# A change to a kernel

A Trainium2 kernel in Tile for eight cores. Each change is traced through the code before it is run; then its result is given, and at the end why.

## The inputs

From the reference program:

~~~python
D_MODEL = 1024
BATCH = 1
SEQ = 512
DEPTH = 2
HEAD_DIM = 64
N_HEADS = D_MODEL // HEAD_DIM
D_MIX = N_HEADS * HEAD_DIM
GLA_HEADS = N_HEADS // 4
NSA_HEADS = N_HEADS // 2
NSA_KV_HEADS = NSA_HEADS // 4
RET_HEADS = N_HEADS - GLA_HEADS - NSA_HEADS
GLA_W = GLA_HEADS * HEAD_DIM
NSA_W = NSA_HEADS * HEAD_DIM
NSA_KV_W = NSA_KV_HEADS * HEAD_DIM
RET_W = RET_HEADS * HEAD_DIM
GLA_LOWRANK = 16
GLA_TAU = 16.0
CHUNK = 64
CMP_LEN = 32
CMP_STRIDE = 16
CMP_HIDDEN = 128
SLC_LEN = 64
SLC_TOPK = 16
WINDOW = 512
Q_BLOCK = 128
ROPE_THETA = 10000.0
D_FF = 2816
FFN_HALF = 0.5
NORM_EPS = 1e-6
NEG_INF = -1e30
FORCED_SCORE = 1e4
N_ADA = 9
IN_SIZES = (GLA_W, GLA_W, GLA_W, GLA_W, GLA_LOWRANK,
            NSA_W, NSA_KV_W, NSA_KV_W, NSA_KV_W, NSA_KV_W, NSA_KV_W, NSA_KV_W, 3 * NSA_HEADS,
            RET_W, RET_W, RET_W, RET_W)
IN_W = sum(IN_SIZES)
IN_SPLITS = tuple(int(s) for s in np.cumsum(IN_SIZES)[:-1])
kernel_name = 'hybrid_gla_nsa_retnet_macaron_adaln'
def setup_float32(seed: int = 0) -> dict:
    key = jax.random.key(0)
    ks = jax.random.split(key, 23)
    f32 = jnp.float32
    def nrm(k, shape, scale):
        return jax.random.normal(k, shape, f32) * scale
    L, D = DEPTH, D_MODEL
    cmp_in = CMP_LEN * HEAD_DIM
    return {
        'x': nrm(ks[0], (BATCH, SEQ, D), 1.0),
        'c': nrm(ks[1], (BATCH, D), 1.0),
        'w_ada': nrm(ks[2], (L, D, N_ADA * D), 0.5 * D ** -0.5),
        'b_ada': nrm(ks[3], (L, N_ADA * D), 0.02),
        'norm_g': 1.0 + nrm(ks[4], (L, 3, D), 0.05),
        'ffn1_in': nrm(ks[5], (L, D, 2 * D_FF), D ** -0.5),
        'ffn1_out': nrm(ks[6], (L, D_FF, D), D_FF ** -0.5),
        'w_in': nrm(ks[7], (L, D, IN_W), D ** -0.5),
        'gla_a2': nrm(ks[8], (L, GLA_LOWRANK, GLA_W), GLA_LOWRANK ** -0.5),
        'gla_a_bias': nrm(ks[9], (L, GLA_W), 0.1),
        'gla_norm_g': 1.0 + nrm(ks[10], (L, HEAD_DIM), 0.05),
        'nsa_pe_k': nrm(ks[11], (L, CMP_LEN, HEAD_DIM), 0.1),
        'nsa_pe_v': nrm(ks[12], (L, CMP_LEN, HEAD_DIM), 0.1),
        'nsa_w1_k': nrm(ks[13], (L, cmp_in, CMP_HIDDEN), cmp_in ** -0.5),
        'nsa_w2_k': nrm(ks[14], (L, CMP_HIDDEN, HEAD_DIM), CMP_HIDDEN ** -0.5),
        'nsa_w1_v': nrm(ks[15], (L, cmp_in, CMP_HIDDEN), cmp_in ** -0.5),
        'nsa_w2_v': nrm(ks[16], (L, CMP_HIDDEN, HEAD_DIM), CMP_HIDDEN ** -0.5),
        'nsa_gate_bias': nrm(ks[17], (L, 3 * NSA_HEADS), 0.1),
        'ret_norm_g': 1.0 + nrm(ks[18], (L, HEAD_DIM), 0.05),
        'w_out': nrm(ks[19], (L, D_MIX, D), D_MIX ** -0.5),
        'ffn2_in': nrm(ks[20], (L, D, 2 * D_FF), D ** -0.5),
        'ffn2_out': nrm(ks[21], (L, D_FF, D), D_FF ** -0.5),
        'final_norm_g': 1.0 + nrm(ks[22], (D,), 0.05),
    }
def setup_float32(seed=0):
    import zlib
    import numpy as np
    out = dict(_drawn_inputs(seed))
    spreads = {}
    factors = {'gla_a_bias': 8.0,
     'gla_norm_g': 7.096,
     'nsa_pe_k': 8.0,
     'nsa_pe_v': 6.659,
     'nsa_w1_k': 3.261,
     'nsa_w2_k': 3.159,
     'nsa_gate_bias': 8.0,
     'ret_norm_g': 7.678}
    for name, (base, spread) in spreads.items():
        noise = np.random.default_rng([zlib.crc32(name.encode()), seed]).standard_normal(out[name].shape)
        drawn = base * np.exp(spread * noise) if base else spread * noise
        out[name] = jnp.asarray(drawn.astype(out[name].dtype))
    for name, factor in factors.items():
        out[name] = (out[name] * factor).astype(out[name].dtype)
    return out
def setup_inputs():
    return {k: jnp.asarray(v).astype(jnp.bfloat16) for k, v in setup_float32(0).items()}
~~~

## The kernel

This version passes the check below. Parts that the changes do not touch are left out, as marked.

~~~python
import math
import numpy as np
import ml_dtypes
import concourse.tile as tile
from concourse import bass, mybir
BF = mybir.dt.bfloat16
F32 = mybir.dt.float32
ACT = mybir.ActivationFunctionType
ALU = mybir.AluOpType
AX = mybir.AxisListType.X
G8 = [list(range(8))]
PSUM = bass.MemoryType.PSUM
L, D, T = 2, 1024, 512
DFF = 2816
FS = DFF // 8
NP = 2
TP = T // NP
TO = TP // 8
NQ = TP // 128
NCH = TP // 64
NEG = -1e30
PACE = 700.0
DEPTH_Q = 3
EPS = 1e-6
AXES = ("core_a", "core_b", "hbm")
def input_shard_spec():
    return {
        "w_ada": (None, AXES, None),
        "c": (None, AXES),
        "ffn1_out": (None, AXES, None),
        "ffn2_out": (None, AXES, None),
    }
# ... lines 33 to 47 left out
    one, zero = np.ones_like(c64), np.zeros_like(s64)
# ... lines 49 to 75 left out
def kernel(tc, ins, outs):
    nc = tc.nc
    V, S, GP, PE, SP = nc.vector, nc.scalar, nc.gpsimd, nc.tensor, nc.sync
    out = outs[0].rearrange("b t d -> (b t) d")
    x_in = ins["x"].rearrange("b t d -> (b t) d")
    LO, HI = slice(0, 64), slice(64, 128)
    from contextlib import ExitStack
    cn = {k: nc.inline_tensor(v, name="cst_" + k) for k, v in _consts().items()}
    with ExitStack() as es:
        E = es.enter_context
# ... lines 86 to 89 left out
        fm = E(tc.tile_pool(name="fm", bufs=2, space=PSUM))
        mm = E(tc.tile_pool(name="mm", bufs=2, space=PSUM))
        tpp = E(tc.tile_pool(name="tp", bufs=2, space=PSUM))
        acp = E(tc.tile_pool(name="ac", bufs=2, space=PSUM))
        last = [None]
        DEP = mybir.DependencyInfo(mybir.DependencyClass.Sync, mybir.DependencyReason.DATA)
        pe_ns = [0.0]
        def mmul(out_, pace=True, **k):
            last[0] = PE.matmul(out_, **k)
            n = 1
            for d_ in out_.shape[1:]:
                n *= d_
            if pace:
                pe_ns[0] += max(25.0, n * 0.52)
            if pace and pe_ns[0] > PACE and pacing[0]:
                pe_ns[0] = 0.0
                held = last[0]
                pump()
                last[0] = held
            return last[0]
        def warm(dst, n):
            for _ in range(n):
                PE.matmul(dst, lhsT=ones[:], rhs=idle[:], start=True, stop=True)
        K = tc.keep_in_program_order
# ... lines 114 to 117 left out
        def pump(n=1):
            for _ in range(n):
                while loads:
                    f = loads.pop(0)
                    i = f()
                    if len(issued) >= DEPTH_Q:
                        tc.add_manual_dep(i.ins, issued[-DEPTH_Q].ins.name, DEP, reason="bounded loads in flight")
                    if gated[0] and last[0] is not None:
                        tc.add_manual_dep(i.ins, last[0].ins.name, DEP, reason="load paced by the matmuls")
                    if not f.small:
                        issued.append(i)
                        break
        def flush(tag):
            while any(f.tag == tag for f in loads):
                pump()
        def queue(tag, out_fn, src, small=False):
            def f():
                return SP.dma_start(out=out_fn(), in_=src)
            f.tag = tag
            f.small = small
            loads.append(f)
        def psfm(shape):
            return fm.tile(shape, F32, name="psfm", tag="fm")
        def big(p, shape):
            return psfm(shape) if p else psmm(shape)
        def psmm(shape, dt=F32):
            return mm.tile(shape, dt, name="psmm", tag="mm")
        def pstp(shape, dt=BF):
            return tpp.tile(shape, dt, name="pstp", tag="tp")
        def psex(shape):
            return acp.tile(shape, F32, name="psex", tag="ac")
        def psac(shape, dt=F32):
            return acp.tile(shape, dt, name="psac", tag="ac")
        def ctile(name, shape, dt, src, eng=None):
            t = cp.tile(shape, dt, name=name)
            (eng or SP).dma_start(out=t[:], in_=src)
            return t
        S.preload_act_table_set("natural_log_exp_and_others")
        ada0 = [wp.tile([128, 9 * 128], BF, name="wada", tag="wada", bufs=8) for _ in range(2)]
# ... lines 157 to 159 left out
        vs1 = cp.tile([128, 128], BF, name="vs1")
        vs2 = cp.tile([72, 128], BF, name="vs2")
        ba = ins["b_ada"].rearrange("l (r q) -> l r q", q=128)
        ident = ctile("ident", [128, 128], BF, cn["ident"][:, :], S)
        S.dma_start(out=vs1[0:72, :], in_=ba[0])
        S.dma_start(out=vs1[72:120, :], in_=ins["norm_g"].rearrange("l s (k q) -> (l s k) q", q=128))
        S.dma_start(out=vs1[120:128, :], in_=ins["final_norm_g"].rearrange("(k q) -> k q", q=128))
        S.dma_start(out=vs2[:, :], in_=ba[1])
# ... lines 168 to 171 left out
        for p in range(NP):
            xr_ = ap.tile([TO, 1024], BF, name="xraw", tag="fs")
            SP.dma_start(out=xr_[:], in_=x_in[bass.ds(pid * TO + p * TP, TO), :])
            xraw.append(xr_)
        ADA = [(0, 0, 16), (0, 16, 48), (0, 48, 72), (1, 0, 72)]
        wada = {}
        def load_ada(i):
            l, a, b = ADA[i]
            for s0 in range(a, b, 9):
                s1 = min(b, s0 + 9)
                def alloc(i=i, s0=s0, s1=s1):
                    t = wp.tile([128, 9 * 128], BF, name="wada", tag="wada", bufs=8)
                    wada[(i, s0)] = t
                    return t[:, 0:(s1 - s0) * 128]
                queue(("ada", i), alloc, ins["w_ada"][l, :, s0 * 128:s1 * 128])
        wada[(0, 0)], wada[(0, 9)] = ada0
        win, wout = {}, {}
        def load_ffn(l, w):
            nm = ("ffn1", "ffn2")[w]
            src = ins[nm + "_in"][l].rearrange("(k p) n -> p k n", p=128)
            def win_alloc(h, k):
                if (l, w) not in win:
                    win[(l, w)] = wp.tile([128, 8, 2 * FS], BF, name="win", tag="win")
                return win[(l, w)][:, k:k + 2, h * FS:(h + 1) * FS]
            def wout_alloc(i, n):
                if (l, w) not in wout:
                    wout[(l, w)] = wp.tile([128, 3, 1024], BF, name="wout", tag="wout")
                return wout[(l, w)][0:n, i, :]
# ... lines 200 to 210 left out
        def load_mix(l):
# ... lines 212 to 218 left out
            def t(nm):
                if nm not in tiles:
                    tiles[nm] = wp.tile(spec[nm][0], BF, name=nm, tag=nm, bufs=spec[nm][1])
                return tiles[nm]
            def q(nm, view, s_):
                queue(("mix", l), lambda: view(t(nm)), s_, small=nm not in ("wf", "wv", "w1", "wo"))
# ... lines 225 to 252 left out
        def sigmoid(dst, src):
            S.activation(dst, src, ACT.Exp, scale=-1.0)
            S.activation(dst, dst, ACT.Ln, bias=1.0)
            S.activation(dst, dst, ACT.Exp, scale=-1.0)
        ones = cp.tile([128, 128], BF, name="ones")
        idle = cp.tile([128, 256], BF, name="idle")
        V.memset(idle[:], 0.0)
        epsc = cp.tile([128, 1], F32, name="epsc")
        V.memset(epsc[:], EPS)
        V.memset(ones[:], 1.0 / 1024)
        csil = cp.tile([128, 2], F32, name="csil")
        sigmoid(csil[:, 0:1], ccol[:])
        cs = cp.tile([128, 1], BF, name="cs")
        V.tensor_tensor(cs[:], csil[:, 0:1], ccol[:], op=ALU.mult)
        vsT = cp.tile([128, 200], F32, name="vsT")
        pt = pstp([128, 200])
# ... lines 269 to 273 left out
        fing = vsT[:, 120:128]
        mod = [cp.tile([128, 72], F32, name=f"mod{l}") for l in range(L)]
        Am = [cp.tile([128, 3, 8], F32, name=f"Am{l}") for l in range(L)]
        Gm = [cp.tile([128, 3, 8], F32, name=f"Gm{l}") for l in range(L)]
        marks = {}
        ORDER = mybir.DependencyInfo(mybir.DependencyClass.NoSync, mybir.DependencyReason.DATA)
        def order(inst, key):
            if key in marks:
                tc.add_manual_dep(inst.ins, marks[key].ins.name, ORDER, reason="issue order")
        def emit_ada(i):
# ... lines 284 to 286 left out
            snd = cp.tile([128, n], F32, name=f"adas{i}")
            ps = psac([128, 72])
            for s0 in range(a, b, 9):
                t = wada[(i, s0)]
                for j in range(s0, min(b, s0 + 9)):
                    mi = PE.matmul(ps[:, j - a:j - a + 1], lhsT=t[:, (j - s0) * 128:(j - s0 + 1) * 128], rhs=cs[:], start=True, stop=True)
                    if i and j == a:
                        K(mi)
            cpi = V.tensor_copy(snd[:], ps[:, 0:n])
            if i:
                K(cpi)
            rcv = ap.tile([128, 8, 72], F32, name="adar", tag="adar", bufs=1)[:, :, 0:n]
# ... lines 299 to 301 left out
            m = mod[l]
            V.tensor_reduce(m[:, a:b], rcv.rearrange("p r j -> p j r"), axis=AX, op=ALU.add)
            V.tensor_tensor(m[:, a:b], m[:, a:b], vsT[:, bcol[l] + a:bcol[l] + b], op=ALU.add)
            for s in range(3):
                if a <= (3 * s + 1) * 8 < b:
                    V.scalar_tensor_tensor(Am[l][:, s, :], m[:, (3 * s + 1) * 8:(3 * s + 2) * 8], 1.0, gnorm(l, s),
                                           op0=ALU.add, op1=ALU.mult)
                if a <= (3 * s + 2) * 8 < b:
                    marks[("ada", i)] = V.tensor_scalar(Gm[l][:, s, :], m[:, (3 * s + 2) * 8:(3 * s + 3) * 8], 1.0 if s == 1 else 0.5,
                                    None, op0=ALU.mult)
        shift = lambda l, s: mod[l][:, 3 * s * 8:3 * s * 8 + 8]
        xres = []
        for p in range(NP):
            xt = cp.tile([128, 8, TO], F32, name=f"xres{p}")
            pt = pstp([128, 8, TO])
            for k in range(8):
                PE.transpose(pt[:, k, :], xraw[p][:, k * 128:(k + 1) * 128], ident[0:TO, 0:TO])
            V.tensor_copy(xt[:], pt[:])
            xres.append(xt)
        emit_ada(0)
        bc = lambda a: a.unsqueeze(2).to_broadcast([128, 8, TO])
        bk = lambda a: a.unsqueeze(1).to_broadcast([128, 8, TO])
        def rsqrt(v, shape, nm, scale=1.0):
            y = ap.tile(shape, F32, name=nm, tag=nm)
            S.activation(y[:], v, ACT.Ln, bias=epsc[0:shape[0]], scale=scale)
            S.activation(y[:], y[:], ACT.Exp, scale=-0.5)
            return y
        def rstd_of(p):
            sq = ap.tile([128, 8, TO], BF, name="sq", tag="sq")
            S.activation(sq[:], xres[p][:], ACT.Square)
            ps = psex([128, TO])
            for k in range(8):
                mmul(ps[:], lhsT=ones[:], rhs=sq[:, k, :], start=k == 0, stop=k == 7)
            return rsqrt(ps[:], [128, TO], "rs_")
        A, B = 0, 1
        def norm(l, s, p):
            xa = ap.tile([128, 8, TO], F32, name="xa", tag="xa")
            GP.tensor_tensor(xa[:], xres[p][:], bc(Am[l][:, s, :]), op=ALU.mult)
            r = rstd_of(p)
            V.tensor_tensor(xa[:], xa[:], bk(r[:]), op=ALU.mult)
            hs = ap.tile([128, 8, TO], BF, name="hs", tag="hs")
            V.tensor_tensor(hs[:], xa[:], bc(shift(l, s)), op=ALU.add)
            hg = ap.tile([128, 8, TP], BF, name=f"hg{p}", tag=f"hg{p}", bufs=1)
            with tc.collective(replica_groups=G8, shared_outs=[hg[:]], sems=1, stream=f"p{p}") as cc:
                inc = cc.remote_dma_broadcast_einops(hg[:], hs[:], remote_sem=cc.sems[0], repeat="R p k t -> S p k (R t)")
                cc.wait_inc(cc.sems[0], inc, acquire=[hg[:]])
            return hg
        v3 = lambda a: a.rearrange("p (r t) -> p r t", t=TO)
        def ffn(l, w, p, hg, behind=None, heat=0):
            s = 2 * w
            wi, wo = win[(l, w)], wout[(l, w)]
            act = ap.tile([128, 3, TP], BF, name="act", tag=f"act{p}")
            sizes = (128, 128, 96)
            parts = ((0, 2, 128), (2, 1, 96))
            ths = []
            for e, h, own in ((0, 0, 1), (1, 0, 1), (0, 1, 0), (1, 1, 1)):
                i0, m, n = parts[e]
                ps = big(p if own else 1 - p, [128, 2, TP])[0:n, 0:m, :]
                if e == 0 and h == 0:
                    warm(ps[:, 0, :], heat)
                for i in range(m):
                    c0 = h * FS + (i0 + i) * 128
                    for k in range(8):
                        mmul(ps[:, i, :], pace=h == 0 or not gated[0], lhsT=wi[:, k, c0:c0 + n], rhs=hg[:, k, :], start=k == 0, stop=k == 7)
                if h == 0:
                    th = ap.tile([128, 2, TP], F32, name="th", tag="th")[0:n, 0:m, :]
                    ths.append(th)
                    sigmoid(th, ps)
                    order(V.tensor_tensor(th, th, ps, op=ALU.mult), behind)
                else:
                    V.tensor_tensor(act[0:n, i0:i0 + m, :], ths[e], ps, op=ALU.mult)
                yield
            yss = [ap.tile([128, 8, 4, TO], BF, name="ys", tag=f"ys{h}") for h in range(2)]
            yrs = [ap.tile([128, 8, 4, TO], BF, name="yr", tag=f"yr{h}") for h in range(2)]
            fl = lambda a: a.rearrange("p r j t -> p r (j t)")
            def outp(ps, h, j2, j, i):
                n = sizes[i]
                mt = h * 4 + j2 * 2 + j
                mmul(ps[:, j, :], pace=not gated[0], lhsT=wo[0:n, i, mt * 128:(mt + 1) * 128], rhs=act[0:n, i, :], start=i == 0, stop=i == 2)
            def evac(ps, h, j2):
                S.copy(yss[h][:, :, j2 * 2:j2 * 2 + 2, :], ps[:].rearrange("p j (r t) -> p r j t", t=TO))
            incs = []
            pss = [big(q, [128, 2, TP]) for q in (1 - p, p)]
            for j2 in range(2):
                for i in range(2):
                    outp(pss[j2], 0, j2, 0, i)
            yield
            for j2 in range(2):
                outp(pss[j2], 0, j2, 0, 2)
                for i in range(3):
                    outp(pss[j2], 0, j2, 1, i)
                evac(pss[j2], 0, j2)
            yield
            with tc.collective(replica_groups=G8, shared_outs=[y[:] for y in yrs], sems=2, stream=f"p{p}") as cc:
                for h in range(2):
                    for j2 in range(2 * h):
                        ps = big((1 - p, p)[j2], [128, 2, TP])
                        for j in range(2):
                            for i in range(3):
                                outp(ps, 1, j2, j, i)
                        evac(ps, 1, j2)
                    incs.append(cc.remote_dma_broadcast_einops(fl(yrs[h][:]), fl(yss[h][:]), remote_sem=cc.sems[h], rearrange="R p S f -> S p R f"))
                for h in range(2):
                    cc.wait_inc(cc.sems[h], incs[h], acquire=[yrs[h][:]])
            yield
            for h in range(2):
                pa = psex([128, 4, TO])
                for r in range(8):
                    mmul(pa[:], pace=not gated[0], lhsT=ident[:], rhs=yrs[h][:, r, :, :], start=r == 0, stop=r == 7)
                update(l, s, p, pa, h * 4, 4)
            yield
        def update(l, s, p, ps, m0, n):
            u = ap.tile([128, 8, TO], F32, name="upd", tag="upd")
            V.tensor_tensor(u[:, 0:n, :], ps[:], Gm[l][:, s, m0:m0 + n].unsqueeze(2).to_broadcast([128, n, TO]), op=ALU.mult)
            V.tensor_tensor(xres[p][:, m0:m0 + n, :], xres[p][:, m0:m0 + n, :], u[:, 0:n, :], op=ALU.add)
        mc = {}
        def load_consts():
            def q(k, shape, dt, src):
                mc[k] = cp.tile(shape, dt, name=k)
                queue(("mix", 0), lambda: mc[k][:], src, small=True)
            for k in ("perm", "causal", "mask2"):
                q(k, [128, 128], BF, cn[k][:, :])
            for k in ("maskc", "validc"):
                q(k, [128, 4, 32], BF, cn[k][:, :, :])
            q("cos", [128, T], BF, cn["cos"][bass.ds(grp, 1), :, :].rearrange("o p t -> (o p) t"))
            q("sin", [128, T], BF, cn["sin"][bass.ds(grp, 1), :, :].rearrange("o p t -> (o p) t"))
            q("seg", [128, TP], F32, cn["seg"][:, :])
            q("vec", [128, 6], F32, cn["vec"][bass.ds(pid, 1), :, :].rearrange("o p t -> (o p) t"))
        mst = {}
        def compress_bias(l):
            w1 = mw[l]["w1"]
            d = mst[l]
            peT = d["peT"]
            pb = [pstp([128, 1], F32) for _ in range(2)]
            for i in range(32):
                for a, rows in ((0, LO), (1, HI)):
                    mmul(pb[a][:], lhsT=w1[rows, i, :], rhs=peT[rows, i:i + 1], start=i == 0, stop=i == 31)
            d["b0"] = pp.tile([128, 2], F32, name="b0")
            d["b0n"] = pp.tile([128, 2], F32, name="b0n")
            for a in range(2):
                V.tensor_copy(d["b0"][:, a:a + 1], pb[a][:])
            V.tensor_scalar(d["b0n"][:], d["b0"][:], -1.0, None, op0=ALU.mult)
        def mix_setup(l):
            wf, wv, w1, w2, wo, pe, a2, sv, gb, ngr = (mw[l][k] for k in ("wf", "wv", "w1", "w2", "wo", "pe", "a2", "sv", "gb", "ngr"))
            d = {}
            d["ksl"] = pp.tile([128, T], BF, name="ksl")
            d["kw"] = pp.tile([64, T], BF, name="kw")
            d["kvc"] = pp.tile([128, T], BF, name="kvc")
            d["vall"] = pp.tile([128, 4, 192], BF, name="vall")
            d["sh"] = pp.tile([128, 2, 32], BF, name="sh")
            d["kcT"] = pp.tile([64, 32], BF, name="kcT")
            d["St"] = pp.tile([128, 9, 64], F32, name="St")
            V.memset(d["St"][HI, 0, :], 0.0)
            mst[l] = d
        def mix(l, p, hg):
            wf, wv, w1, w2, wo, pe, a2, sv, gb, ngr = (mw[l][k] for k in ("wf", "wv", "w1", "w2", "wo", "pe", "a2", "sv", "gb", "ngr"))
            d = mst[l]
            sl = slice(p * TP, (p + 1) * TP)
            ksl, kw, kvc, vall, sh, kcT, St = (d[k] for k in ("ksl", "kw", "kvc", "vall", "sh", "kcT", "St"))
            ALLR = slice(0, 128)
            n0 = 0 if p == 0 else (p * TP) // 16 - 1
            n1 = ((p + 1) * TP) // 16 - 1
            NN, NC = n1 - n0, n1
            c64 = lambda a: a.rearrange("p (c i) -> p c i", i=64)
            b3 = lambda a: a.unsqueeze(2).to_broadcast([128, NQ, 64])
            ft = lambda nm: ap.tile([128, TP], F32, name=nm, tag=nm, bufs=2 if nm == "bb" else 1)
            bt = lambda nm: ap.tile([128, TP], BF, name=nm, tag=nm)
            nbig = [0]
            def wide(shape):
                nbig[0] += 1
                return big(nbig[0] % 2, shape)
            def proj(c0, n):
                ps = wide([128, TP])
                for k in range(8):
                    mmul(ps[0:n, :], lhsT=wf[:, k, c0:c0 + n], rhs=hg[:, k, :], start=k == 0, stop=k == 7)
                return ps
            def rot(raw, dst, rows):
                t1, t2 = bt("t1"), bt("t2")
                GP.tensor_tensor(t1[rows], raw[rows], mc["cos"][rows, sl], op=ALU.mult)
                V.tensor_tensor(t2[rows], raw[rows], mc["sin"][rows, sl], op=ALU.mult)
                pr = wide([128, TP])
                mmul(pr[rows], lhsT=mc["perm"][rows, rows], rhs=t2[rows, :], start=True, stop=False)
                mmul(pr[rows], lhsT=ident[rows, rows], rhs=t1[rows, :], start=False, stop=True)
                S.copy(dst, pr[rows])
            p2 = proj(384, 80)
            lrs = ap.tile([128, TP], BF, name="lrs", tag="lrs")
            S.copy(lrs[64:80], p2[64:80])
            raw2 = ap.tile([64, TP], BF, name="raw2", tag="raw2")
# ... lines 490 to 500 left out
            if p == A:
                d["ab"] = pp.tile([128, 1], F32, name="ab")
# ... lines 503 to 513 left out
            if p == A:
                pt = pstp([128, 32])
                K(PE.transpose(pt[:], pe[:], ident[0:32, 0:32]))
                d["peT"] = pp.tile([128, 32], BF, name="peT")
                S.copy(d["peT"][:], pt[:])
            p3 = proj(256, 128)
            V.tensor_copy(kvc[:, sl], p3[:])
            rot0 = bt("rot0")
            rot(raw0, rot0[:], ALLR)
            yield
            Eb = bt("Eb")
            Ei = bt("Ei")
            El = ap.tile([128, NCH], F32, name="El", tag="El")
            S.activation(Eb[HI], bb[HI], ACT.Exp)
            S.activation(Ei[HI], bb[HI], ACT.Exp, scale=-1.0)
            S.activation(El[HI].unsqueeze(2), c64(bb[HI, :])[:, :, 63:64], ACT.Exp)
            gl = ap.tile([128, NQ, 67], F32, name="gl", tag="gl")
            sg = ap.tile([128, NQ, 67], F32, name="sg", tag="sg")
            for b in range(NQ):
                pv = wide([128, 259])
                for k in range(8):
                    mmul(pv[:], lhsT=hg[:, k, b * 128:(b + 1) * 128], rhs=wv[:, k, :], start=k == 0, stop=k == 7)
                S.copy(vall[:, p * NQ + b, :], pv[:, 0:192])
                S.copy(gl[:, b, 0:64], pv[:, 192:256])
                V.tensor_tensor(gl[:, b, 64:67], pv[:, 256:259], gb[:], op=ALU.add)
                if b == 0:
                    rot(raw2, kw[:, sl], LO)
                    qd, kd, kd2 = bt("qd"), bt("kd"), bt("kd2")
                    V.tensor_tensor(kd[HI], ksl[HI, sl], Ei[HI], op=ALU.mult)
                    V.tensor_tensor(qd[HI], rot0[HI], Eb[HI], op=ALU.mult)
                    GP.tensor_tensor(c64(kd2[HI, :]), c64(kd[HI, :]), El[HI].unsqueeze(2).to_broadcast([64, NCH, 64]), op=ALU.mult)
                yield
            if p == A:
                compress_bias(l)
            kv16 = kvc[:].rearrange("p (n j) -> p j n", j=16)
            ph = [psac([128, NN]) for _ in range(2)]
            for i in range(32):
                for a, rows in ((0, LO), (1, HI)):
                    mmul(ph[a][:], lhsT=w1[rows, i, :], rhs=kv16[rows, i % 16, n0 + i // 16:n1 + i // 16], start=i == 0, stop=i == 31)
            th = ap.tile([128, 2 * NN], F32, name="thc", tag="thc")
            for a in range(2):
                S.activation(th[:, a * NN:(a + 1) * NN], ph[a][:], ACT.Exp, scale=-1.0, bias=d["b0n"][:, a:a + 1])
            S.activation(th[:], th[:], ACT.Ln, bias=1.0)
            S.activation(th[:], th[:], ACT.Exp, scale=-1.0)
            for a in range(2):
                V.scalar_tensor_tensor(sh[:, a, n0:n1], ph[a][:], d["b0"][:, a:a + 1], th[:, a * NN:(a + 1) * NN], op0=ALU.add, op1=ALU.mult)
            yield
            pk = pstp([128, NQ, 64])
            for b in range(NQ):
                PE.transpose(pk[:, b, :], kd2[HI, b * 128:(b + 1) * 128], ident[HI, HI])
            k2T = ap.tile([128, NQ, 64], BF, name="k2T", tag="k2T")
            S.copy(k2T[:], pk[:])
            pat = big(p, [128, TP])
            for b in range(NQ):
                bs = slice(b * 128, (b + 1) * 128)
                mmul(pat[:, bs], lhsT=kd[HI, bs], rhs=qd[HI, bs], start=True, stop=True)
            at = bt("at")
            V.tensor_tensor(at[:].rearrange("p (b i) -> p b i", i=128), pat[:].rearrange("p (b i) -> p b i", i=128),
                            mc["mask2"][:].unsqueeze(1).to_broadcast([128, NQ, 128]), op=ALU.mult)
            sums = ap.tile([128, NQ, 3], F32, name="sums", tag="sums")
            def scores(b, a, kk):
                gq = p * NQ + b
                bs = slice(b * 128, (b + 1) * 128)
                nk = gq + 1
                ps = big(p, [128, 512])
                if gq:
                    mmul(ps[:, 0:gq * 128], lhsT=rot0[LO, bs], rhs=kk[LO, 0:gq * 128], start=True, stop=True)
                mmul(ps[:, gq * 128:nk * 128], lhsT=rot0[LO, bs], rhs=kk[LO, gq * 128:nk * 128], start=True, stop=False)
                mmul(ps[:, gq * 128:nk * 128], lhsT=ident[:], rhs=mc["causal"][:], start=False, stop=True)
                nm = ap.tile([128, 1], F32, name="nm", tag="nm", bufs=4)
                V.tensor_reduce(nm[:], ps[:, 0:nk * 128], axis=AX, op=ALU.max, negate=True)
                pr = ap.tile([128, 256 * (p + 1)], BF, name="pr", tag=f"pr{p}", bufs=4)
                S.activation(pr[:, 0:nk * 128], ps[:, 0:nk * 128], ACT.Exp, bias=nm[:], accum_out=sums[:, b, 1 + a:2 + a])
                return pr
            def flip(b, a, pr, pT):
                nk = p * NQ + b + 1
                ptp = pstp([128, 512], F32)
                for k in range(nk):
                    ks_ = slice(k * 128, (k + 1) * 128)
                    mmul(ptp[:, ks_], lhsT=pr[:, ks_], rhs=dg[:, b, 1 + a, :], start=True, stop=True)
                if a:
                    S.copy(pT[:, a, 0:nk * 128], ptp[:, 0:nk * 128])
                else:
                    V.tensor_copy(pT[:, a, 0:nk * 128], ptp[:, 0:nk * 128])
            prs = {}
            prs[0, 0] = scores(0, 0, ksl)
            prs[0, 1] = scores(0, 1, kw)
            pk_ = pstp([64, NN], F32)
            mmul(pk_[:], lhsT=w2[:, 0, :], rhs=sh[:, 0, n0:n1], start=True, stop=True)
            S.copy(kcT[:, n0:n1], pk_[:])
            pv_ = pstp([32, 64], F32)
            mmul(pv_[0:NC], lhsT=sh[:, 1, 0:NC], rhs=w2[:, 1, :], start=True, stop=True)
            vcs = ap.tile([32, 64], BF, name="vcs", tag="vcs")
            S.copy(vcs[0:NC], pv_[0:NC])
            yield
            prs[1, 0] = scores(1, 0, ksl)
            sigmoid(sg[:], gl[:])
            psc = big(p, [128, NQ, 32])
            for b in range(NQ):
                bs = slice(b * 128, (b + 1) * 128)
                mmul(psc[:, b, 0:NC], lhsT=raw0[LO, bs], rhs=kcT[:, 0:NC], start=True, stop=False)
                mmul(psc[:, b, 0:NC], lhsT=ident[:], rhs=mc["maskc"][:, p * NQ + b, 0:NC], start=False, stop=True)
            mxc = ap.tile([128, NQ], F32, name="mxc", tag="mxc")
            V.tensor_reduce(mxc[:], psc[:, :, 0:NC], axis=AX, op=ALU.max)
            dc = ap.tile([128, NQ, 32], F32, name="dc", tag="dc")
            V.tensor_tensor(dc[:, :, 0:NC], psc[:, :, 0:NC], mxc[:].unsqueeze(2).to_broadcast([128, NQ, NC]), op=ALU.subtract)
            S.activation(dc[:, :, 0:NC], dc[:, :, 0:NC], ACT.Exp)
            ec = ap.tile([128, NQ, 32], BF, name="ec", tag="ec")
            V.tensor_tensor(ec[:, :, 0:NC], dc[:, :, 0:NC], mc["validc"][:, p * NQ:(p + 1) * NQ, 0:NC], op=ALU.mult)
            V.tensor_reduce(mxc[:], ec[:, :, 0:NC], axis=AX, op=ALU.add)
            V.tensor_scalar(sums[:, :, 0], mxc[:], 1e-30, None, op0=ALU.max)
            prs[1, 1] = scores(1, 1, kw)
            cf = ap.tile([128, NQ, 3], F32, name="cf", tag="cf")
            V.reciprocal(cf[:], sums[:])
            V.tensor_tensor(cf[:], sg[:, :, 64:67], cf[:], op=ALU.mult)
            dg = ap.tile([128, NQ, 3, 128], BF, name="dg", tag="dg")
            for b in range(NQ):
                for a in range(3):
                    V.tensor_scalar(dg[:, b, a, :], ident[:], cf[:, b, a:a + 1], None, op0=ALU.mult)
            pTs = {b: ap.tile([128, 2, 512], BF, name="pT", tag="pT") for b in range(NQ)}
            pkv = [psac([128, NQ, 64]) for _ in range(2)]
            for c in range(NCH):
                rows = slice((c % 2) * 64, (c % 2) * 64 + 64)
                mmul(pkv[c % 2][HI, c // 2, :], lhsT=k2T[rows, c // 2, :], rhs=vall[rows, p * NQ + c // 2, 128:192],
                     start=True, stop=True)
            c0 = p * NCH
            for c in range(NCH):
                V.scalar_tensor_tensor(St[HI, c0 + c + 1, :], St[HI, c0 + c, :], El[HI, c:c + 1],
                                       pkv[c % 2][HI, c // 2, :], op0=ALU.mult, op1=ALU.add)
            Sb = ap.tile([128, NCH, 64], BF, name="Sb", tag="Sb")
            S.copy(Sb[HI], St[HI, c0:c0 + NCH, :])
            yield
            po = big(p, [128, NQ, 64])
            for b in range(NQ):
                bs = slice(b * 128, (b + 1) * 128)
                mmul(po[:, b, :], lhsT=at[:, bs], rhs=vall[:, p * NQ + b, 128:192], start=True, stop=False)
                for c in (2 * b, 2 * b + 1):
                    rw = slice((c % 2) * 64, (c % 2) * 64 + 64)
                    mmul(po[rw, b, :], lhsT=qd[HI, c * 64:(c + 1) * 64], rhs=Sb[HI, c, :], start=False, stop=True)
            mean = ap.tile([128, NQ], F32, name="mean", tag="mean")
            V.tensor_reduce(mean[:], po[:], axis=AX, op=ALU.add)
            V.tensor_scalar(mean[:], mean[:], mc["vec"][:, 1:2], None, op0=ALU.mult)
            oc = ap.tile([128, NQ, 64], F32, name="oc", tag="oc")
            V.tensor_tensor(oc[:], po[:], b3(mean[:]), op=ALU.subtract)
            flip(0, 0, prs[0, 0], pTs[0])
            flip(0, 1, prs[0, 1], pTs[0])
            if p == A:
                ng = pp.tile([128, 64], F32, name="ng")
                K(V.tensor_scalar(ng[:], ngr[:, 0, :], mc["vec"][:, 3:4], None, op0=ALU.mult))
                V.scalar_tensor_tensor(ng[:], ngr[:, 1, :], mc["vec"][:, 4:5], ng[:], op0=ALU.mult, op1=ALU.add)
                d["ng"] = ng
            GP.tensor_tensor(sg[:, :, 0:64], sg[:, :, 0:64], d["ng"][:].unsqueeze(1).to_broadcast([128, NQ, 64]), op=ALU.mult)
            GP.tensor_tensor(sg[:, :, 0:64], sg[:, :, 0:64], gl[:, :, 0:64], op=ALU.mult)
            sqo = ap.tile([128, NQ, 64], F32, name="sqo", tag="sqo")
            S.activation(sqo[:], oc[:], ACT.Square)
            var = ap.tile([128, NQ], F32, name="varo", tag="varo")
            V.tensor_reduce(var[:], sqo[:], axis=AX, op=ALU.add)
            rso = rsqrt(var[:], [128, NQ], "ro_", scale=1.0 / 64)
            V.tensor_tensor(oc[:], oc[:], b3(rso[:]), op=ALU.mult)
            ocat = ap.tile([128, NQ, 64], BF, name="ocat", tag="ocat")
            V.tensor_tensor(ocat[:], oc[:], sg[:, :, 0:64], op=ALU.mult)
            yield
            pct = pstp([32, NQ, 128], F32)
            for b in range(NQ):
                mmul(pct[0:NC, b, :], lhsT=ec[:, b, 0:NC], rhs=dg[:, b, 0, :], start=True, stop=True)
            ecT = ap.tile([32, NQ, 128], BF, name="ecT", tag="ecT")
            S.copy(ecT[0:NC], pct[0:NC])
            flip(1, 0, prs[1, 0], pTs[1])
            flip(1, 1, prs[1, 1], pTs[1])
            yield
            pm = psac([128, TP])
            for b in range(NQ):
                bs = slice(b * 128, (b + 1) * 128)
                nk = p * NQ + b + 1
                mmul(pm[LO, bs], lhsT=vcs[0:NC], rhs=ecT[0:NC, b, :], start=True, stop=False)
                for a in range(2):
                    for k in range(nk):
                        mmul(pm[LO, bs], lhsT=vall[:, k, a * 64:(a + 1) * 64], rhs=pTs[b][:, a, k * 128:(k + 1) * 128],
                             start=False, stop=a == 1 and k == nk - 1)
            for b in range(NQ):
                mmul(pm[HI, b * 128:(b + 1) * 128], lhsT=ocat[:, b, :], rhs=ident[:], start=True, stop=True)
            omix = bt("omix")
            S.copy(omix[:], pm[:])
            orx = ap.tile([128, 8, TO], BF, name="orx", tag="orx")
            with tc.collective(replica_groups=G8, shared_outs=[orx[:]], sems=1, stream=f"p{p}") as cc:
                inc = cc.remote_dma_broadcast_einops(orx[:], v3(omix[:]), remote_sem=cc.sems[0], rearrange="R p S f -> S p R f")
                cc.wait_inc(cc.sems[0], inc, acquire=[orx[:]])
            yield
            py = big(p, [128, 8, TO])
            warm(py[:].rearrange("p m t -> p (m t)"), 0)
            for mt in range(8):
                for r in range(8):
                    mmul(py[:, mt, :], pace=not gated[0], lhsT=wo[:, r, mt * 128:(mt + 1) * 128], rhs=orx[:, r, :], start=r == 0, stop=r == 7)
            update(l, 1, p, py, 0, 8)
            yield
        def final(p):
            xb = ap.tile([128, 8, TO], BF, name="xb", tag="hs")
            V.tensor_tensor(xb[:], xres[p][:], bc(fing), op=ALU.mult)
            sq = ap.tile([128, 8, TO], BF, name="sq", tag="sq")
            S.activation(sq[:], xres[p][:], ACT.Square)
            ps = psex([TO, 1])
            for k in range(8):
                mmul(ps[:], lhsT=sq[:, k, :], rhs=ones[:, 0:1], start=k == 0, stop=k == 7)
            r = rsqrt(ps[:], [TO, 1], "rf_")
            pt = pstp([TO, 1024])
            for k in range(8):
                PE.transpose(pt[:, k * 128:(k + 1) * 128], xb[:, k, :], ident[:])
            fst = ap.tile([TO, 1024], BF, name="fs", tag="fs")
            fs = [fst[:, h * 512:(h + 1) * 512] for h in range(2)]
            V.tensor_scalar(fs[0], pt[:, 0:512], r[:], None, op0=ALU.mult)
            S.activation(fs[1], pt[:, 512:1024], ACT.Copy, scale=r[:])
            if p == A:
                both = wp.tile([TO, 2, 8, 512], BF, name="fg", tag="wo", bufs=1)
                fg = [both[:, h] for h in range(2)]
            else:
                fg = [wp.tile([TO, 8, 512], BF, name="fg", tag="win")[:] for h in range(2)]
            with tc.collective(replica_groups=G8, shared_outs=fg, sems=2, stream=f"p{p}") as cc:
                incs = [cc.remote_dma_broadcast_einops(fg[h], fs[h], remote_sem=cc.sems[h], repeat="R p f -> S p R f") for h in range(2)]
                for h in range(2):
                    cc.wait_inc(cc.sems[h], incs[h], acquire=[fg[h]])
            for h in range(2):
                SP.dma_start(out=out[p * TP:(p + 1) * TP, h * 512:(h + 1) * 512].rearrange("(r t) d -> t r d", t=TO), in_=fg[h])
        hg = [None] * NP
        def step(g, n=1):
            for _ in range(n):
                next(g)
# ... lines 740 to 743 left out
        hg[B] = norm(0, 0, B)
        pacing[0] = True
        with tc.manual_schedule(engines={mybir.EngineType.PE}):
            fB = None
            for l in range(L):
                fA = ffn(l, 0, A, hg[A], heat=14 if l == 0 else 0)
                if l == 0:
                    step(fA, 4)
                    emit_ada(1)
                else:
                    step(fA, 2)
                    step(fB)
# ... lines 756 to 758 left out
                step(fA, 3)
                fB = ffn(l, 0, B, hg[B], behind=("ada", 1) if l == 0 else None)
                step(fB, 2)
                step(fA)
# ... lines 763 to 766 left out
                if l == 0:
                    load_ada(3)
                    load_ffn(1, 0)
                gated[0] = True
                mix_setup(l)
                mA = mix(l, A, hg[A])
                step(mA, 2)
                step(fB)
                step(mA, 2)
                hg[B] = norm(l, 1, B)
                step(mA, 4)
                mB = mix(l, B, hg[B])
                step(mB)
                if l == 0:
                    emit_ada(2)
                step(mA)
                step(mB, 2)
                step(mA)
                step(mB)
                step(mA)
                step(mB, 3)
                step(mA)
                step(mB)
                hg[A] = norm(l, 2, A)
                step(mB)
                flush(("ffn", l, 1))
                step(mB)
                fA = ffn(l, 1, A, hg[A], heat=0)
                step(fA)
                step(mB)
                step(fA, 2)
                step(mB)
                step(fA, 2)
                hg[B] = norm(l, 2, B)
# ... lines 801 to 818 left out
~~~

## The check

Each version is built for the chip and then run in the instruction-level simulator with its race detector on. The run must end, and the outputs must be finite and agree with the reference within bounds. A version can fail by a data race, a semaphore race, a deadlock, NaN or inf, wrong values, a read of memory that it has not written, or a refusal by the build. The simulator fills memory that was never written with NaN and refuses most reads of bytes that still belong to an earlier tile. Tile gives a tile its slot at its first write; tiles of one tag take their slots in the order in which the code first writes them, while other ready work may be reordered; a deadlock over slots is found when the kernel is built.

## Change 1, to the kernel above

~~~diff
--- before.py
+++ after.py
@@ -590,7 +590,7 @@
                 ptp = pstp([128, 512], F32)
                 for k in range(nk):
                     ks_ = slice(k * 128, (k + 1) * 128)
-                    mmul(ptp[:, ks_], lhsT=pr[:, ks_], rhs=dg[:, b, 1 + a, :], start=True, stop=True)
+                    mmul(ptp[:, ks_], lhsT=pr[:, ks_], rhs=dg[:, b, a, :], start=True, stop=True)
                 if a:
                     S.copy(pT[:, a, 0:nk * 128], ptp[:, 0:nk * 128])
                 else:
@@ -622,24 +622,27 @@
             V.tensor_tensor(ec[:, :, 0:NC], dc[:, :, 0:NC], mc["validc"][:, p * NQ:(p + 1) * NQ, 0:NC], op=ALU.mult)
             V.tensor_reduce(mxc[:], ec[:, :, 0:NC], axis=AX, op=ALU.add)
             V.tensor_scalar(sums[:, :, 0], mxc[:], 1e-30, None, op0=ALU.max)
+            yield
             prs[1, 1] = scores(1, 1, kw)
             cf = ap.tile([128, NQ, 3], F32, name="cf", tag="cf")
             V.reciprocal(cf[:], sums[:])
             V.tensor_tensor(cf[:], sg[:, :, 64:67], cf[:], op=ALU.mult)
-            dg = ap.tile([128, NQ, 3, 128], BF, name="dg", tag="dg")
+            dg = ap.tile([128, NQ, 2, 128], BF, name="dg", tag="dg")
             for b in range(NQ):
-                for a in range(3):
-                    V.tensor_scalar(dg[:, b, a, :], ident[:], cf[:, b, a:a + 1], None, op0=ALU.mult)
+                for a in range(2):
+                    V.tensor_scalar(dg[:, b, a, :], ident[:], cf[:, b, 1 + a:2 + a], None, op0=ALU.mult)
+            ecs = ap.tile([128, NQ, 32], BF, name="ecs", tag="ecs")
+            V.tensor_tensor(ecs[:, :, 0:NC], ec[:, :, 0:NC], cf[:, :, 0:1].to_broadcast([128, NQ, NC]), op=ALU.mult)
             pTs = {b: ap.tile([128, 2, 512], BF, name="pT", tag="pT") for b in range(NQ)}
-            pkv = [psac([128, NQ, 64]) for _ in range(2)]
+            pkv = psac([128, NCH, 64])
             for c in range(NCH):
                 rows = slice((c % 2) * 64, (c % 2) * 64 + 64)
-                mmul(pkv[c % 2][HI, c // 2, :], lhsT=k2T[rows, c // 2, :], rhs=vall[rows, p * NQ + c // 2, 128:192],
+                mmul(pkv[HI, c, :], lhsT=k2T[rows, c // 2, :], rhs=vall[rows, p * NQ + c // 2, 128:192],
                      start=True, stop=True)
             c0 = p * NCH
             for c in range(NCH):
                 V.scalar_tensor_tensor(St[HI, c0 + c + 1, :], St[HI, c0 + c, :], El[HI, c:c + 1],
-                                       pkv[c % 2][HI, c // 2, :], op0=ALU.mult, op1=ALU.add)
+                                       pkv[HI, c, :], op0=ALU.mult, op1=ALU.add)
             Sb = ap.tile([128, NCH, 64], BF, name="Sb", tag="Sb")
             S.copy(Sb[HI], St[HI, c0:c0 + NCH, :])
             yield
@@ -673,9 +676,9 @@
             ocat = ap.tile([128, NQ, 64], BF, name="ocat", tag="ocat")
             V.tensor_tensor(ocat[:], oc[:], sg[:, :, 0:64], op=ALU.mult)
             yield
-            pct = pstp([32, NQ, 128], F32)
+            pct = pstp([32, NQ, 128])
             for b in range(NQ):
-                mmul(pct[0:NC, b, :], lhsT=ec[:, b, 0:NC], rhs=dg[:, b, 0, :], start=True, stop=True)
+                PE.transpose(pct[0:NC, b, :], ecs[:, b, 0:NC], ident[:])
             ecT = ap.tile([32, NQ, 128], BF, name="ecT", tag="ecT")
             S.copy(ecT[0:NC], pct[0:NC])
             flip(1, 0, prs[1, 0], pTs[1])
@@ -774,7 +777,7 @@
                 step(fB)
                 step(mA, 2)
                 hg[B] = norm(l, 1, B)
-                step(mA, 4)
+                step(mA, 5)
                 mB = mix(l, B, hg[B])
                 step(mB)
                 if l == 0:
@@ -788,7 +791,7 @@
                 step(mA)
                 step(mB)
                 hg[A] = norm(l, 2, A)
-                step(mB)
+                step(mB, 2)
                 flush(("ffn", l, 1))
                 step(mB)
                 fA = ffn(l, 1, A, hg[A], heat=0)
~~~

### Trace

1. Hunks in order.
 - `flip`: the diagonal index into `dg` goes from `1 + a` to `a`.
 - `mix`, scores stage: a `yield` is added after `sums[:, :, 0]`; `dg` shrinks to `[128, NQ, 2, 128]`; the new tile `ecs` `[128, NQ, 32]` bf16 is added.
 - `pkv`: two `psac` tiles `[128, NQ, 64]` become one `[128, NCH, 64]` (tag `ac`, bufs 2); the state update reads `pkv[HI, c, :]`.
 - `pct`: it turns from F32 matmuls by a diagonal into bf16 transposes of `ecs`.
 - Driver: `step(mA, 4)` becomes 5; one `step(mB)` becomes 2.

2. Does `flip` still pick the right diagonals? The new loop writes `dg[:, b, a, :]` from `cf[:, b, 1 + a:2 + a]` for a = 0, 1. So index 0 holds the slc coefficient and index 1 the window coefficient. `flip(b, a, ...)` reads `dg[:, b, a, :]`. For b=0,a=0 this is cf column 1, as before; for b=1,a=1 it is cf column 2, as before. The only other reader of `dg` was `pct`, which now reads `ecs`. The indices agree.

3. Is `cf` complete when read? `sums[:, b, 1 + a]` is filled by the `accum_out` of the four `scores` calls, the last being `prs[1, 1] = scores(1, 1, kw)`, which still precedes `V.reciprocal(cf[:], sums[:])`. Column 0 comes from the `V.tensor_scalar` before the new yield. All six columns per partition are written, and Tile orders these accesses.

4. Is `ecs` legal and written? NC = n1 is 15 for p=0 and 31 for p=1. `ec[:, :, 0:NC]` is written by the `validc` multiply. `cf[:, :, 0:1].to_broadcast([128, NQ, NC])` expands a size-1 last dimension. VectorE takes both from SBUF starting at partition 0, so the differing-quadrant hazard does not arise. The transposes read `ecs[:, b, 0:NC]`, exactly the written columns. Per slot, `dg` loses 2*128*2 = 512 bytes and `ecs` adds 128, so space does not grow if both take the pool's same buffer count.

5. Is the `pct` transpose legal? `pstp` defaults to BF, the dtype of `ecs`. Input `[128, NC]` against `ident[:]` 128x128 gives output `[NC, 128]`, matching `pct[0:NC, b, :]`. The Trainium skill's PSUM page warns that 2-byte transposes write pairs in 4-byte words. Here each run is 128 elements, even, unit step, starting at byte 0 or 256, so each lands where addressed. `S.copy(ecT[0:NC], pct[0:NC])` reads the same rows. In value, out[n, q] = ec[q, n]*cf[q, 0], the same product as before apart from where bf16 rounding falls. This closes.

6. Do the added steps match the added yield? The old `mA` total is 2+2+4+1+1+1+1 = 12; the new total is 13. The old `mB` total is 1+2+1+3+1+1+1+1+1 = 12; the new one is 13. The printed body of `mix` had 10 yields, so two must lie in the omitted lines; one added yield matches one added step per generator. `mA` has then passed the Sb yield at the same driver point as before. `mB` stops after the `sums[:, :, 0]` line while `norm(l, 2, A)` is issued, then advances two yields past Sb.

7. Can the new stop strand a slot? `psc` of B comes from `big(1)`, tag `fm`; its last reader, the `dc` subtract, is before the new yield. `norm` for A takes a `psex` slot, tag `ac`, which is consumed by its own `rsqrt`. `pkv` of B is created after that and its readers follow in the same segment. `prs` of B has four slots on its own tag `pr1`. No cycle follows from the printed lines.

8. Do the single-tile bytes fit? NCH = 256/64 = 4, so `[128, 4, 64]` F32 is 1024 bytes, within one 2 KiB bank. The old pair used 512 bytes in each of two banks. So what was the second bank for? Run the loop. c=0: rows 0-63, output `pkv[HI, 0, :]`, bytes 0-255. c=1: rows 64-127, output bytes 256-511. c=2: rows 0-63, bytes 512-767. c=3: rows 64-127, bytes 768-1023.
 Every output is on partitions 64-127. In the old code even c wrote bank 0 of the pair and odd c bank 1, so each row tile owned a bank. Now both row tiles write the same bank and the same two quadrants.

9. Are c=0 and c=1 ordered by anything? They are adjacent on PE under `manual_schedule`, with a contraction of 64 each, in row groups 0-63 and 64-127. The Trainium skill's tensor-engine page says matmuls in distinct row groups run concurrently, starting about 4 ns apart. Its PSUM page says different row tiles must not access one bank at the same time, and that two such TensorE writes into one bank × quadrant raise PSUM_COLLISION, measured at four or more columns per matmul. Each matmul here has 64 columns.
 Does Tile insert a wait? For two TensorE writes it gives queue order only, and this is the exception where queue order is not enough. `pace` may call `pump()`, but that only issues a load on SP behind a matmul; it never makes PE wait. Both matmuls need the same `k2T` and the same `vall` block, so c=1 has no input of its own left to wait for. Disjoint columns do not help, because the conflict is by bank and quadrant.

10. Could `start=True` on all four lose values apart from that? Each clears the written bits of the bank's quadrants, not the data, and no group accumulates across matmuls. The values would stand if the writes were serialized, so the concurrent access is the fault.

11. Are neighbouring places different? `ph` and `pb` keep separate tiles for LO and HI rows. In `po`, the matmul from `at` uses all 128 rows and those from `qd` always use HI, so there is no pair of disjoint row tiles. In `pm`, the short-K `vcs` matmul shares its rows with the full-K ones beside it. Only `pkv` newly mixes disjoint row tiles in one bank.

12. Weighing: the `dg` indices, `ecs`, the transpose, the yield counts and space all close. The merged `pkv` puts unordered writes from row tiles 0-63 and 64-127 into one bank × quadrant, back to back, on every core, in both layers and both halves. It is first met at c=0/c=1 of the first `mA`. The forecast is a PSUM bank conflict, reported as a data race.

Verdict before the run: it fails with a data race (chance of passing: 5 in 100).

### Result

The version failed with a data race.

~~~text
concourse.bass_interp.WorkerRaceCondition: Worker process crashed during simulation: 1 (exit code 1), 2 (exit code 1), 3 (exit code 1), 4 (exit code 1), 5 (exit code 1), 6 (exit code 1), 7 (exit code 1), 8 (exit code 1)
Worker 1 raised bass_rust.PsumBankConflict: PSUM bank conflict (core 0): PE WRITE(psac_1098) and the earlier PE WRITE(psac_1098) both use PSUM bank 6, partitions 64-95, and nothing orders them: the earlier instruction is PE instruction #986 and engine PE is only synchronized with PE instructions through #970. PSUM collision: two Tensor Engine matmuls from different row tiles (stationary operands at SBUF partitions 0 and 64, tiling mode 64x64) write the same PSUM bank quadrant (partitions 64-127 and 64-127) without ordering. The PE array runs different row tiles of one tiling mode concurrently; [cut]
Prior Instruction I-1099 :  PE Matmult out=[dt.float32@psac_1098_set+16384:[[256, 64], [1, 64]]] in=[dt.bfloat16@vall_677_set+128:[[768, 64], [1, 64]], dt.bfloat16@k2T_1022_set:[[128, 64], [1, 64]]] start_tensor_calc=True stop_tensor_calc=True tile_size=(64, 64) tile_position=(0, 64) ldweights=False  layer=timed_kernel
Current Instruction I-1100 :  PE Matmult out=[dt.float32@psac_1098_set+16448:[[256, 64], [1, 64]]] in=[dt.bfloat16@vall_677_set+49280:[[768, 64], [1, 64]], dt.bfloat16@k2T_1022_set+8192:[[128, 64], [1, 64]]] start_tensor_calc=True stop_tensor_calc=True tile_size=(64, 64) tile_position=(64, 64) ldweights=False  layer=timed_kernel
Prior Instruction Traceback:
File "kernel.py", line 780, in kernel
step(mA, 5)
File "kernel.py", line 742, in step
next(g)
File "kernel.py", line 640, in mix
mmul(pkv[HI, c, :], lhsT=k2T[rows, c // 2, :], rhs=vall[rows, p * NQ + c // 2, 128:192],
~~~

## Trying a fix

Steps 8 and 9 found this. Instructions I-1099 and I-1100 are `c=0` and `c=1`: operands at SBUF partitions 0 and 64, both writing `psac_1098`, bank 6, partitions 64-127. PE is synchronized only through #970, before #986. Each row tile needs its own `pkv` tile again.

~~~diff
--- before.py
+++ after.py
@@ -635,13 +635,13 @@
             V.tensor_tensor(ecs[:, :, 0:NC], ec[:, :, 0:NC], cf[:, :, 0:1].to_broadcast([128, NQ, NC]), op=ALU.mult)
             pTs = {b: ap.tile([128, 2, 512], BF, name="pT", tag="pT") for b in range(NQ)}
-            pkv = psac([128, NCH, 64])
+            pkv = [psac([128, NQ, 64]) for _ in range(2)]
             for c in range(NCH):
                 rows = slice((c % 2) * 64, (c % 2) * 64 + 64)
-                mmul(pkv[HI, c, :], lhsT=k2T[rows, c // 2, :], rhs=vall[rows, p * NQ + c // 2, 128:192],
+                mmul(pkv[c % 2][HI, c // 2, :], lhsT=k2T[rows, c // 2, :], rhs=vall[rows, p * NQ + c // 2, 128:192],
                      start=True, stop=True)
             c0 = p * NCH
             for c in range(NCH):
                 V.scalar_tensor_tensor(St[HI, c0 + c + 1, :], St[HI, c0 + c, :], El[HI, c:c + 1],
-                                       pkv[HI, c, :], op0=ALU.mult, op1=ALU.add)
+                                       pkv[c % 2][HI, c // 2, :], op0=ALU.mult, op1=ALU.add)
             Sb = ap.tile([128, NCH, 64], BF, name="Sb", tag="Sb")
             S.copy(Sb[HI], St[HI, c0:c0 + NCH, :])
~~~

Even `c` writes one bank and odd `c` the other, so each row tile owns its bank, and the state update reads the same places. Tag `ac` has two slots: `ph` and the `psex` of `norm` are read out before `pkv` needs them, so no slot cycle appears. The message stopped the run before `ecs`, the bf16 `pct` and B's extra stop were tried; their indices and counts close on the printed lines, which leaves a small risk. Chance of passing: 91 in 100.

The patched version passed the check.

The run confirms that the three restored places cure the fault: even `c` and odd `c` write separate banks again. It also shows the rest of change 1 passing together, though no hunk was tested alone and the patched version was not run on a chip. The merged `pkv` is given up, with its one `ac` slot instead of two. "counts close on the printed lines" is false: the printed body holds 11 yields of 13, and two are placed in left-out lines. No other printed place needs the repair.

## Why change 1 failed

The PSUM page of the Trainium skill gives the deciding rule: different row tiles of one tiling mode may not write one bank quadrant unordered. By its tensor-engine page they run concurrently, and queue order does not separate them. Before the change, `pkv[c % 2]` chose between two live tiles, so each row tile had its own bank.

A chip would be harmed: the same page measured error 1004 at four or more fp32 columns per matmul, and these write 64 (this kernel on a chip: not run).

The trace in hindsight. The forecast was right, by the right cause. Steps 8 and 9 decided it.

Step 6 is false in "then advances two yields past Sb". B stands at the new yield, its eighth if the two left-out yields come early in `mix`; `step(mB, 2)` runs to the `Sb` yield and then to the `ocat` yield, so it ends one yield past `Sb`. The totals of 12 and 13 recount correctly from the driver, but placing two more yields rests on left-out lines.

The failing run stopped before settling the transposes, `ecs` and the added stop of B. The patched version keeps all of them and passed, so together they hold in the check.

To carry over. When PSUM tiles are merged to save a bank, list for each matmul the start partition of its stationary operand and its output bank and quadrant; disjoint columns do not protect writes from different row tiles of one tiling mode into one bank and quadrant when nothing orders them.
